# A change to a kernel

A Trainium2 kernel in raw Bass. Each change is traced through the code before it is run; then its result is given, and at the end why.

## The inputs

From the reference program:

~~~python
D_MODEL = 1024
BATCH = 1
SEQ = 256
DEPTH = 4
CHUNK = 64
N_MIXERS = 3
EPS = 1e-6
D_FF = 4 * D_MODEL
MEM_LEN = 256
X_HEADS = 4
X_HEAD_DIM = 256
X_WIDTH = X_HEADS * X_HEAD_DIM
SSM_D_INNER = 2 * D_MODEL
SSM_HEAD_DIM = 64
SSM_HEADS = SSM_D_INNER // SSM_HEAD_DIM
SSM_GROUPS = 8
SSM_HPG = SSM_HEADS // SSM_GROUPS
SSM_STATE = 128
SSM_CONV = 4
SSM_BC = SSM_GROUPS * SSM_STATE
SSM_CONV_DIM = SSM_D_INNER + 2 * SSM_BC
SSM_IN = SSM_D_INNER + SSM_CONV_DIM + SSM_HEADS + X_WIDTH
DIFF_HEADS = 8
DIFF_HEAD_DIM = 64
DIFF_V_DIM = 2 * DIFF_HEAD_DIM
DIFF_QK = DIFF_HEADS * 2 * DIFF_HEAD_DIM
DIFF_WIDTH = DIFF_HEADS * DIFF_V_DIM
DIFF_IN = 2 * DIFF_QK + DIFF_WIDTH + X_WIDTH
Q_BLOCK = 128
SGU_BLOCK = 128
SGU_GROUPS = 8
SGU_WIDTH = D_MODEL
SGU_GROUP_DIM = SGU_WIDTH // SGU_GROUPS
SGU_IN = 2 * SGU_WIDTH + X_WIDTH
N_SSM = (DEPTH + 2) // 3
N_DIFF = (DEPTH + 1) // 3
N_SGU = DEPTH // 3
kernel_name = 'hybrid_streaming_encoder_trunk'
~~~

The reference program's inputs, by name, type and shape:

~~~text
x: float32 [1, 256, 1024]
mem: float32 [1, 256, 1024]
norm_mix: float32 [4, 1024]
norm_ffn: float32 [4, 1024]
mem_norm: float32 [1024]
w_mem_kv: float32 [4, 1024, 2048]
xq_norm: float32 [4, 256]
xk_norm: float32 [4, 256]
w_ff1: float32 [4, 1024, 4096]
w_ff2: float32 [4, 4096, 1024]
w_in_ssm: float32 [2, 1024, 7200]
ssm_conv_w: float32 [2, 4, 4096]
ssm_conv_b: float32 [2, 4096]
ssm_dt_bias: float32 [2, 32]
ssm_a_log: float32 [2, 32]
ssm_d: float32 [2, 32]
ssm_gate_norm: float32 [2, 2048]
w_out_ssm: float32 [2, 3072, 1024]
w_in_diff: float32 [1, 1024, 4096]
diff_q_norm: float32 [1, 64]
diff_k_norm: float32 [1, 64]
diff_lq1: float32 [1, 64]
diff_lk1: float32 [1, 64]
diff_lq2: float32 [1, 64]
diff_lk2: float32 [1, 64]
diff_sub_norm: float32 [1, 128]
w_out_diff: float32 [1, 2048, 1024]
w_in_sgu: float32 [1, 1024, 3072]
sgu_v_norm: float32 [1, 1024]
sgu_w_s: float32 [1, 8, 128, 128]
sgu_b_s: float32 [1, 8, 128]
w_out_sgu: float32 [1, 2048, 1024]
~~~

## The kernel

This version passes the check below. Parts that the changes do not touch are left out, as marked.

~~~python
import math
from contextlib import ExitStack
import numpy as np
import concourse.bass as bass
from concourse import mybir
F32 = mybir.dt.float32
F32R = mybir.dt.float32r
I32 = mybir.dt.int32
ALU = mybir.AluOpType
ACT = mybir.ActivationFunctionType
AX = mybir.AxisListType
P = 128
D, SEQ, DEPTH, DFF = 1024, 256, 4, 4096
MEM = 256
TT = SEQ // P
XH, XD = 4, 256
DIN, SH, SG, SHD, SN, TAPS = 2048, 32, 8, 64, 128, 4
HPG = SH // SG
GW = DIN // SG
# ... lines 20 to 24 left out
COLS = 512
UK = 2
# ... lines 27 to 36 left out
_n = 0
for _name, _w in (("norm_mix", DEPTH * 8), ("norm_ffn", DEPTH * 8), ("mem_norm", 8), ("xq", DEPTH * 2), ("xk", DEPTH * 2),
                  ("conv_w", 2 * TAPS * 32), ("conv_b", 2 * 32), ("gate", 2 * 16), ("dq", 1), ("dk", 1), ("dsub", 1), ("b_s", 8)):
    PC[_name] = _n
    _n += _w
NPC = _n
RW = {"dt_bias": 0, "a_log": 64, "ssm_d": 128, "lq1": 192, "lk1": 256, "lq2": 320, "lk2": 384}
NRW = 448
CN = {"ident": 0, "upto": 128, "after": 256, "dist": 384, "sgu_mask": 384 + 384}
NCN = CN["sgu_mask"] + 128
# ... lines 47 to 54 stand in the diff
}
LATE = 2.0
class Job:
    def __init__(self, plan, banks, act, dve):
        self.banks, self.readers = banks, (act, dve)
        self.done = self.act = self.dve = 0
        self.before = []
        for b in banks:
            old = plan.last.get(b)
            if old is not None and old not in self.before:
# ... lines 65 to 67 left out
    def is_read(self):
        return self.done and (self.act or not self.readers[0]) and (self.dve or not self.readers[1])
    def finish(self, plan):
        plan.n_jobs += 1
        self.done = plan.n_jobs
# ... lines 73 to 76 left out
    def read_dve(self, plan):
        if self.readers[1]:
            plan.n_dve += 1
            self.dve = plan.n_dve
class Plan:
# ... lines 82 to 95 left out
    def step(self, kind, **kw):
        kw["kind"] = kind
        kw.setdefault("w", len(self.units))
        kw["low_later"] = self.low_later
        self.steps.append(kw)
        self.n[kind, "placed"] = self.n.get((kind, "placed"), 0) + 1
        a, d, p = COST.get(kind, (0, 0, 0))
        self.work(a, d, p)
        return kw
# ... lines 105 to 112 left out
        banks = (2 * self.pair, 2 * self.pair + 1)
        self.until(lambda: all(b not in self.last or self.last[b].is_read() for b in banks))
        return Job(self, banks, act, dve)
    def misc_job(self, act, dve, read=True):
        for _ in range(len(self.misc)):
            self.misc_at += 1
            bank = self.misc[self.misc_at % len(self.misc)]
            if bank not in self.last or self.last[bank].is_read():
                break
        job = Job(self, (bank,), act, dve)
        job.finish(self)
        if read:
            job.read_act(self)
            job.read_dve(self)
        return job
# ... lines 128 to 161 left out
    def unit(self, form, src, weight, job, first, last, part, at=None, nf=0, then=None):
# ... lines 163 to 189 left out
        job = self.misc_job(True, True)
# ... lines 191 to 229 left out
        job = self.stream_job(True, True)
        self.block("nat", src, weight, col, job, lambda: self.row_norm(job, groups, r, dst, 4 * n, gain))
    def plain(self, form, src, weight, col, evac, **kw):
        job = self.stream_job(True, False)
# ... lines 234 to 254 left out
        job = self.misc_job(True, True, read=False)
# ... lines 256 to 271 left out
        job = self.misc_job(True, True)
# ... lines 273 to 437 left out
    def ssm(self, i, l):
# ... lines 439 to 449 left out
        job = self.misc_job(False, True, read=False)
        job.done = 0
        self.n_jobs -= 1
        self.unit("dt", "hT", ("dt", l, 0), job, True, True, self.parts["hT"][3], then=lambda: self.spawn(self.dt_chain(i, l, job)))
        conv, xs_act, z_act = {}, {}, {}
        self.decay_act = None
        self.norm_ahead = True
        def silu(job, ft):
            yield 1, "conv"
            job.read_act(self)
            job.read_dve(self)
# ... lines 461 to 464 left out
            if ft < 16:
                yield 2 if ft == 4 else 1, "xs_turn"
                jobs = [self.misc_job(True, False) for _ in range(TT)]
                self.step("xs_turn", k=ft // 4, conv=conv[ft], jobs=jobs)
                xs_act[ft // 4] = jobs[-1].act
# ... lines 470 to 482 left out
        def gaps(g):
            while ("r", g) not in ready:
                yield 1
            self.step("ssd_gap", g=g, l=l, n=l * SG + g, decay=self.decay_act)
            ready["gap", g] = True
        def weighted(g):
            while g // 2 not in xs_act or ("gap", g) not in ready or (g and ("xd", g - 1) not in ready):
                yield 1
            self.step("ssd_xd", g=g, l=l, n=l * SG + g, xs=xs_act[g // 2], done_y=ready["y", g - 2] if g > 1 else 0)
            ready["xd", g] = True
        ready = {}
        def groups():
            yield from rows(0)
            self.spawn(rows(1))
# ... lines 497 to 511 stand in the diff
                    self.spawn(weighted(g + 1), 1)
                if g + 2 < SG:
                    self.spawn(rows(g + 2), 1)
# ... lines 515 to 529 stand in the diff
            self.step("yg_square", g=g, n=n)
            if g in (3, 5, 7):
                self.spawn(group_norm({3: (0, 1, 2, 3), 5: (4, 5), 7: (6, 7)}[g]), 1)
            yield 1
        def group_norm(gs):
            n = self.count("gn")
            self.step("group_r", what=SSM, n=n, first=gs[0] * TT, count=len(gs) * TT, squares=("yg_sq", l * SG + gs[-1] + 1))
            yield 2, "group_scale"
            for g in gs:
                k = self.count("mix")
                self.step("group_scale", g=g, gn=n)
                yield 1, "turn"
                self.parts["mix", g] = self.turn("mix", g, "act", (g, 8 + g), (g, 8 + g), ("gate", 16 * l + 2 * g), ("mix_new", k))
        for what, k in (("bc", 16), ("bc", 24), ("xs", 0), ("z", 0), ("xs", 1), ("bc", 20), ("z", 1), ("bc", 28), ("q", 0), ("xs", 2), ("z", 2),
# ... lines 544 to 554 left out
            elif what == "z":
                z_act[k] = self.plain("nat", "hT", w, k * COLS, "z", nb=k).act
# ... lines 557 to 567 left out
    def dt_chain(self, i, l, job):
        job.read_dve(self)
        self.step("dt", job=job)
        yield 1
        tj = self.misc_job(False, True)
        self.step("dt_turn", l=l, n=l + 1, dtT=job.dve, job=tj)
        yield 1
        self.step("dt_soft", l=l, n=l + 1, expa=self.n["expa"])
        yield 8
        job = self.misc_job(True, False)
        self.step("decay", n=l + 1, job=job)
        self.decay_act = job.act
    def diff(self, i, l):
# ... lines 581 to 587 left out
        def one(h):
# ... lines 589 to 592 left out
            jobs = [self.misc_job(False, True) for _ in range(2)]
            self.step("d_score", h=h, qk=max(self.ready["dq", h // 4], self.ready["dk", h // 4]), jobs=jobs)
            yield 1, "d_exp"
            self.step("d_exp", h=h)
# ... lines 597 to 610 left out
        def heads():
            for h in range(DH):
                while not self.turned(("dq", h // 4), ("dk", h // 4)) or h // 4 not in dv_act:
                    yield 1
                self.spawn(one(h))
                yield 4
# ... lines 617 to 645 left out
    def sgu(self, i, l):
# ... lines 647 to 666 left out
        def mixing():
            for half in range(2):
                jobs = []
                for t in range(TT):
                    jobs.append(self.misc_job(False, True))
                    self.step("sgu_mix", t=t, half=half, u_act=u_act[half], job=jobs[-1])
                    yield 1
                for m in range(2 * half, 2 * half + 2):
                    at = (2 * m, 2 * m + 1)
                    self.parts["mix", m] = self.turn("mix", m, "act", at, at, None, ("dve_free", jobs[-1].dve))
# ... lines 677 to 694 left out
def bass_trunk(nc, A, out):
# ... lines 696 to 698 left out
    with ctx:
        at = [-(-nc.sbuf_base // 64) * 64]
        def sb(name, shape, dt=F32, offset=None):
            size = -(-int(np.prod(shape[1:])) * (2 if dt == mybir.dt.bfloat16 else 4) // 32) * 32
            if offset is None:
                offset = at[0]
                at[0] += size
            return nc.alloc_sbuf_tensor_at(name, shape, dt, offset=offset)
# ... lines 707 to 724 left out
        consts = sb("consts_sb", [P, NCN])
        pc = sb("percol_sb", [P, NPC])
        o_rw = here()
        rw = sb("rows_sb", [P, NRW])
        st = sb("stats", [P, 272])
        nt = sb("nt", [P, TT, COLS])
        o_s1 = here()
        at[0] += 4096
        o_s2 = here()
# ... lines 734 to 741 stand in the diff
        assert here() <= nc.sbuf_usable_end, here() - nc.sbuf_usable_end
        bcT = sb("bcT", [P, 16, SEQ], F32, o_act)
        xs = sb("xs", [P, TT, DIN], F32, o_act + 24 * SEQ * 4)
        dqT = sb("dqT", [P, 8, SEQ], F32, o_act)
        dkT = sb("dkT", [P, 8, SEQ], F32, o_act + 8 * SEQ * 4)
        dv = sb("dv", [P, TT, D], F32, o_act + 24 * SEQ * 4)
        xp = sb("xp", [P, 2, 2 * SEQ], F32, o_hT)
        xpT = sb("xpT", [P, 2, 2 * SEQ], F32, o_hT + 4096)
        xsT = sb("xsT", [P, 4, SEQ], F32, o_s1)
        gap = [[sb("gap00", [P, HPG * P], F32, o_s2), sb("gap01", [P, HPG * P], F32, o_s2 + 2048)],
               [sb("gap10", [P, HPG * P], F32, o_act + 22 * SEQ * 4), sb("gap11", [P, HPG * P], F32, o_act + (24 + 22) * SEQ * 4)]]
        E = sb("E", [P, TT, HPG * P], F32, o_s2 + 4096)
# ... lines 754 to 775 left out
        expa, decay = stat(32), stat(64)
# ... lines 777 to 781 left out
        ps = ctx.enter_context(nc.psum_tensor("ps", [P, 8, 512], F32))
# ... lines 783 to 787 left out
        job_done, act_free, dve_free = sem("job_done"), sem("act_free"), sem("dve_free")
# ... lines 789 to 794 left out
        act_chain, dve_chain = sem("act_chain"), sem("dve_chain")
# ... lines 796 to 800 left out
        cs_out, gap_new, e_new, m_new, xdt_new, xw_new, yg_new, yg_sq = [sem(n) for n in ("cs_out", "gap_new", "e_new", "m_new", "xdt_new", "xw_new", "yg_new", "yg_sq")]
# ... lines 802 to 805 left out
        ready_sems = {"mem_in0": mem_in[0], "mem_in1": mem_in[1], "mem_in2": mem_in[2], "mem_in3": mem_in[3], "xn_new": xn_new, "mix_new": mix_new, "dve_free": dve_free}
        ident = consts[:, CN["ident"]:CN["ident"] + P]
        upto = consts[:, CN["upto"]:CN["upto"] + P]
        after = consts[:, CN["after"]:CN["after"] + P]
# ... lines 810 to 836 left out
        def _(sp):
# ... lines 838 to 877 left out
            sp.wait_ge(dve_free, plan.x_halves[0])
# ... lines 879 to 884 left out
        def _(pool):
# ... lines 886 to 908 left out
            def heads(a, n=HPG):
                return a.rearrange("p (h c) -> p h c", h=n)
# ... lines 911 to 923 left out
            for s in steps:
# ... lines 925 to 961 left out
                elif k == "ssd_xd":
# ... lines 963 to 965 left out
                    if s["done_y"]:
                        pool.wait_ge(job_done, s["done_y"])
# ... lines 968 to 975 left out
                elif k == "group_r":
                    pool.wait_ge({"yg_sq": yg_sq, "act_free": act_free, "sg_red": sg_red}[s["squares"][0]], s["squares"][1])
                    a, n = s["first"], s["count"]
                    rsqrt(r_y[:, a:a + n], ssy[:, a:a + n], {SSM: GW, DIFF: 2 * DHD, SGU: SGW}[s["what"]]).then_inc(gr_new, 1)
            lo_to(NU)
        @block.tensor
        def _(pe):
            def banks_free(job):
                for b in job.before:
                    if b.act:
                        pe.wait_ge(act_free, b.act)
                    if b.dve:
                        pe.wait_ge(dve_free, b.dve)
            def split(job):
                pe.wait_ge(act_free, job.act)
                pe.wait_ge(dve_free, job.dve)
# ... lines 992 to 997 left out
            for s in steps:
                k = s["kind"]
                if k == "mm":
# ... lines 1001 to 1009 left out
                    if u == 0:
                        pe.wait_ge(w_half, 1)
                        pe.wait_ge(w0_lo, 1)
                        for c in range(UK):
# ... lines 1014 to 1020 left out
                            for t in range(TT):
                                o, tok, n = ps[:, job.banks[t], :], slice(t * P, (t + 1) * P), slice(c * COLS, (c + 1) * COLS)
# ... lines 1023 to 1025 left out
                                mm = pe.matmul(o, al, w_hi_t[:, 0, n], start=False, stop=False)
                        mm.then_inc(w_used, 1)
# ... lines 1028 to 1031 left out
                    if s["form"] == "nat":
                        for t in range(TT):
                            o = ps[:, job.banks[t], :]
                            tok = slice(t * P, (t + 1) * P)
                            for c in range(UK):
# ... lines 1037 to 1040 left out
                                mm = pe.matmul(o, al, wh[:, n], start=False, stop=last and c == UK - 1)
                            if s.get("tail") and t == 0:
                                mm.then_inc(tail_done, 1)
                    elif s["form"] == "feat":
                        for c in range(UK):
                            ah, al = hi[:, s["at"][0][c], :], lo[:, s["at"][1][c], :]
                            for f in range(4):
# ... lines 1048 to 1050 left out
                                pe.matmul(o, wh[:, n], al, start=False, stop=False, skip_group_check=True)
                                mm = pe.matmul(o, wl[:, n], ah, start=False, stop=last and c == UK - 1, skip_group_check=True)
                    elif s["form"] == "wide":
                        for c in range(UK):
                            kt = s["at"][0][c]
                            for f in range(4):
                                o = ps[:, job.banks[f], :]
                                n = slice(c * COLS + f * P, c * COLS + (f + 1) * P)
                                pe.matmul(o.rearrange("p (a b) -> p a b", a=2), wh[:, n], hT2[:, :, kt, :], start=first and c == 0, stop=False,
                                          skip_group_check=True)
                        for c in range(UK):
                            kt = s["at"][0][c]
                            for f in range(4):
                                o = ps[:, job.banks[f], :]
                                n = slice(c * COLS + f * P, c * COLS + (f + 1) * P)
                                mm = pe.matmul(o[:, 0:SEQ], wl[:, n], hT2[:, 0, kt, :], start=False, stop=last and c == UK - 1,
                                               skip_group_check=True)
                    else:
                        o = ps[:, job.banks[0], 0:SEQ]
                        for kt in range(8):
                            n = slice(kt * P, (kt + 1) * P)
                            pe.matmul(o, wh[:, n], hi[:, kt, :], start=kt == 0, stop=False)
                            pe.matmul(o, wh[:, n], lo[:, kt, :], start=False, stop=False)
                            mm = pe.matmul(o, wl[:, n], hi[:, kt, :], start=False, stop=kt == 7)
                    mm.then_inc(w_used if plan.release[u][0] == "used" else job_done, 1)
                elif k == "turn":
                    banks_free(s["job"])
                    pe.wait_ge(ready_sems[s["ready"][0]], s["ready"][1])
                    src, m, b = src_view(s["src"]), s["m"], s["job"].banks[0]
                    for f in range(2):
                        for t in range(TT):
                            bf = 4 if s["src"] == "mem" and m == 0 and f else b
                            mm = pe.transpose(ps[:, bf, f * SEQ + t * P:f * SEQ + (t + 1) * P], src[:, t, (2 * m + f) * P:(2 * m + f + 1) * P], ident)
                    mm.then_inc(job_done, 1)
                    if s["src"] == "mem" and m == 0:
                        keep_busy(7)
                elif k == "nt_turn":
                    banks_free(s["job"])
                    pe.wait_ge(dve_free, s["nt"])
                    m, b = s["m"], s["job"].banks[0]
                    for f in range(2):
                        for t in range(TT):
                            mm = pe.transpose(ps[:, b, f * SEQ + t * P:f * SEQ + (t + 1) * P], nt[:, t, (2 * m + f) * P:(2 * m + f + 1) * P], ident)
                    mm.then_inc(job_done, 1)
                elif k == "dt_turn":
                    banks_free(s["job"])
                    pe.wait_ge(dve_free, s["dtT"])
                    for t in range(TT):
                        mm = pe.transpose(ps[:, s["job"].banks[0], t * SH:(t + 1) * SH], dtT[0:SH, t * P:(t + 1) * P], ident[0:SH, 0:SH])
                    mm.then_inc(job_done, 1)
                elif k == "decay":
                    banks_free(s["job"])
# ... lines 1103 to 1108 left out
                elif k == "xs_turn":
                    pe.wait_ge(conv_out, s["conv"])
                    for t, job in enumerate(s["jobs"]):
                        banks_free(job)
                        for f in range(4):
                            mm = pe.transpose(ps[:, job.banks[0], f * P:(f + 1) * P], xsT[:, f, t * P:(t + 1) * P], ident)
                        mm.then_inc(job_done, 1)
                elif k == "ssd_a":
                    g, n = s["g"], s["n"]
# ... lines 1118 to 1135 stand in the diff
                        pe.wait_ge(m_new, 2 * n + b + 1)
                        for h in range(HPG):
                            c0 = h * P - (h % 2) * SHD
# ... lines 1139 to 1149 stand in the diff
                    for m, job in enumerate(s["jobs"]):
                        banks_free(job)
                        r = slice(m * DHD, (m + 1) * DHD)
                        pe.matmul(ps[:, job.banks[0], 0:P], dqT[r, h, 0:P], dkT[r, h, 0:P], start=True, stop=True, skip_group_check=True)
                        pe.matmul(ps[:, job.banks[0], P:P + SEQ], dqT[r, h, P:2 * P], dkT[r, h, :], start=True, stop=True,
                                  skip_group_check=True).then_inc(job_done, 1)
                elif k == "d_turn":
                    h, job = s["h"], s["job"]
                    banks_free(job)
                    pe.wait_ge(d_a, h + 1)
                    a, b = dS[:, h % 2, 0, :], job.banks[0]
                    pe.transpose(ps[:, b, 0:P], a[:, 0:P], ident)
                    pe.transpose(ps[:, b, P:2 * P], a[:, P:2 * P], ident)
                    pe.transpose(ps[:, b, 2 * P:3 * P], a[:, 2 * P:3 * P], ident).then_inc(job_done, 1)
                elif k == "d_av":
                    h, job = s["h"], s["job"]
                    banks_free(job)
                    pe.wait_ge(act_free, s["dT"])
                    pe.wait_ge(act_free, s["dv"])
                    c, b = slice(h * P, (h + 1) * P), job.banks[0]
                    pe.matmul(ps[:, b, 0:P], daT[:, 0:P], dv[:, 0, c], start=True, stop=True, skip_group_check=True)
                    pe.matmul(ps[:, b, P:2 * P], daT[:, P:2 * P], dv[:, 0, c], start=True, stop=False, skip_group_check=True)
                    pe.matmul(ps[:, b, P:2 * P], daT[:, 2 * P:3 * P], dv[:, 1, c], start=False, stop=True,
                              skip_group_check=True).then_inc(job_done, 1)
                elif k == "sgu_mix":
                    t, half, job = s["t"], s["half"], s["job"]
                    banks_free(job)
                    pe.wait_ge(sg_w, 1)
                    pe.wait_ge(sg_v, 1)
                    for q in range(4):
                        g = 4 * half + q
                        mm = pe.matmul(ps[:, job.banks[0], q * P:(q + 1) * P], wsT[:, g, :],
                                       mix[:, t, D + g * P:D + (g + 1) * P], start=True, stop=True, skip_group_check=True)
                    mm.then_inc(job_done, 1)
                elif k == "x_score":
                    banks_free(s["job"])
                    pe.wait_ge(act_free, s["qk"])
                    for t in range(TT):
                        for c in range(2):
                            mm = pe.matmul(ps[:, s["job"].banks[0], t * MEM:(t + 1) * MEM], qT[:, 2 * s["h"] + c, t * P:(t + 1) * P],
                                           kT[:, 2 * s["h"] + c, :], start=c == 0, stop=c == 1, skip_group_check=True)
                    mm.then_inc(job_done, 1)
                elif k == "x_turn":
                    banks_free(s["job"])
                    pe.wait_ge(x_pn, s["n"] + 1)
                    p = xp[:, s["n"] % 2, :]
                    for c in range(2):
                        for t in range(TT):
                            mm = pe.transpose(ps[:, s["job"].banks[0], c * SEQ + t * P:c * SEQ + (t + 1) * P],
                                              p[:, t * MEM + c * P:t * MEM + (c + 1) * P], ident)
                    mm.then_inc(job_done, 1)
                elif k == "x_out":
                    banks_free(s["job"])
# ... lines 1203 to 1205 left out
                    for c in range(2):
                        for mt in range(2):
                            e0 = s["h"] * XD + c * P
                            mm = pe.matmul(ps[:, s["job"].banks[0], c * SEQ:(c + 1) * SEQ], v[:, mt, e0:e0 + P],
                                           pT[:, mt * SEQ:(mt + 1) * SEQ], start=mt == 0, stop=mt == 1, skip_group_check=True)
                    mm.then_inc(job_done, 1)
        @block.scalar
        def _(act):
# ... lines 1214 to 1219 left out
            def cast_to(n):
                while cast[0] < min(n, NU):
# ... lines 1222 to 1227 left out
                    if u == 0:
                        act.activation(w_hi_t[:, 0, COLS:UNIT], raw[:, 0, COLS:UNIT], ACT.Copy).then_inc(w_hi, 1)
                    else:
                        act.activation(w_hi_t[:, u % RING, :], raw[:, u % RING, :], ACT.Copy).then_inc(w_hi, 1)
# ... lines 1232 to 1239 left out
            act.activation(junk[:, 0:P], ident, ACT.Copy).then_inc(act_chain, 1)
# ... lines 1241 to 1243 left out
            act.activation(w_hi_t[:, 0, 0:COLS], raw[:, 0, 0:COLS], ACT.Copy).then_inc(w_half, 1)
            act.wait_ge(gain_in, 16)
            for s in steps:
# ... lines 1247 to 1260 left out
                elif k == "ssq":
# ... lines 1262 to 1265 left out
                    else:
# ... lines 1267 to 1270 left out
                        if s["x_dve"]:
                            act.wait_ge(dve_free, s["x_dve"])
# ... lines 1273 to 1279 left out
                elif k == "turn":
                    job, hi, g = s["job"], T[s["dst"]][0], gains(s)
                    b = job.banks[0]
                    act.wait_ge(job_done, job.done)
# ... lines 1284 to 1289 left out
                elif k == "nt_turn":
                    dst = {"kT": kT, "qT": qT, "dq": dqT, "dk": dkT}[s["dst"]]
                    act.wait_ge(job_done, s["job"].done)
                    if s["dst"] == "qT":
                        i = s["gain"][1]
                        for f in range(2):
                            ins = act.activation(dst[:, s["tile"] + f, :], ps[:, s["job"].banks[0], f * SEQ:(f + 1) * SEQ], ACT.Copy,
                                                 scale=gx16[:, 2 * i + f:2 * i + f + 1])
                    else:
                        ins = act.activation(dst[:, s["tile"]:s["tile"] + 2, :].rearrange("p a b -> p (a b)"), ps[:, s["job"].banks[0], :], ACT.Copy,
                                             scale=gq8 if s["dst"] == "dq" else 1.0)
                    ins.then_inc(act_free, 1)
                elif k == "norm_sq":
                    job = s["job"]
                    act.wait_ge(job_done, job.done)
                    for t in range(TT):
                        if s["groups"] == 2:
                            for q in range(2):
                                c = slice(q * SEQ, (q + 1) * SEQ)
# ... lines 1309 to 1313 left out
                elif k == "evac":
                    job, e = s["job"], s["evac"]
                    c = slice(s["nb"] * COLS, (s["nb"] + 1) * COLS)
                    dst = {"v": v, "dv": dv, "z": mix, "gelu": mix}[e]
                    f = {"v": ACT.Copy, "dv": ACT.Copy, "z": ACT.Silu, "gelu": ACT.Gelu}[e]
                    scale = scale_of(s) if e != "z" else lambda t: 1.0
                    act.wait_ge(job_done, job.done)
# ... lines 1321 to 1323 left out
                elif k == "conv":
                    job, h = s["job"], s["half"]
                    dst = xsT if s["ft"] < 16 else bcT[:, s["ft"] - 16:s["ft"] - 12, :]
                    act.wait_ge(job_done, job.done)
# ... lines 1328 to 1332 left out
                elif k == "silu":
                    dst = xsT[:, :, :] if s["ft"] < 16 else bcT[:, s["ft"] - 16:s["ft"] - 12, :]
                    act.wait_ge(dve_free, s["dve"])
# ... lines 1336 to 1339 left out
                elif k == "decay":
                    act.wait_ge(job_done, s["job"].done)
                    b = s["job"].banks[0]
                    act.activation(decay[:, :].rearrange("p (a c) -> p a c", a=2), ps[:, b, 0:P].rearrange("p (a c) -> p a c", a=2)[:, :, 0:SH], ACT.Exp)
                    act.wait_ge(setup_done, 2)
                    act.activation(cs[:, :], ps[:, b, SH:3 * SH], ACT.Copy)
                    act.activation(csT[0:TT * SH, :], ps[0:TT * SH, b, P:2 * P], ACT.Copy).then_inc(act_free, 1)
                    act.wait_ge(act_free, s["job"].act)
                    act.dma_start(cs_rows[s["n"] - 1], csT[0:TT * SH, :]).then_inc(cs_out, 16)
                elif k == "xs_turn":
                    for t, job in enumerate(s["jobs"]):
                        act.wait_ge(job_done, job.done)
                        act.activation(xs[:, t, s["k"] * COLS:(s["k"] + 1) * COLS], ps[:, job.banks[0], :], ACT.Copy).then_inc(act_free, 1)
                elif k == "ssd_a":
                    jobs = s["jobs"]
                    n = s["n"]
                    for b in range(TT):
                        if s["done_y"][b]:
# ... lines 1358 to 1369 stand in the diff
                        ins = act.activation(junk[:, 0:GW], mix[:, t, s["g"] * GW:(s["g"] + 1) * GW], ACT.Square,
                                             accum_out=ssy[:, TT * s["g"] + t:TT * s["g"] + t + 1])
                        if t == 0:
                            link(ins)
                    ins.then_inc(yg_sq, 1)
                    act.wait_ge(yg_sq, s["n"] + 1)
                elif k == "group_scale":
                    act.wait_ge(gr_new, s["gn"])
                    for t in range(TT):
                        m = mix[:, t, s["g"] * GW:(s["g"] + 1) * GW]
                        ins = act.activation(m, m, ACT.Copy, scale=r_y[:, TT * s["g"] + t:TT * s["g"] + t + 1])
                    ins.then_inc(mix_new, 1)
                elif k == "d_exp":
# ... lines 1383 to 1390 left out
                elif k == "d_turn":
                    act.wait_ge(job_done, s["job"].done)
                    act.activation(daT[:, :], ps[:, s["job"].banks[0], 0:384], ACT.Copy).then_inc(act_free, 1)
                elif k == "d_av":
                    h, job = s["h"], s["job"]
                    act.wait_ge(job_done, job.done)
                    for t in range(TT):
                        r = drs[:, 4 * (h % 2) + 2 * t:4 * (h % 2) + 2 * t + 1]
                        o = ps[:, job.banks[0], t * P:(t + 1) * P]
                        act.activation(mix[:, t, h * P:(h + 1) * P], o, ACT.Copy, scale=r)
# ... lines 1401 to 1406 left out
                elif k == "sgu_sq":
                    act.wait_ge(act_free, s["v_act"])
                    for t in range(TT):
                        c = slice(D + s["nb"] * COLS, D + (s["nb"] + 1) * COLS)
                        ins = act.activation(qT[:, 4 * s["nb"] + 2 * t:4 * s["nb"] + 2 * t + 2, :].rearrange("p a b -> p (a b)"), mix[:, t, c], ACT.Square)
                    ins.then_inc(sg_sq, 1)
                elif k == "x_exp":
                    n = s["n"]
                    act.wait_ge(dve_free, s["job"].dve)
# ... lines 1416 to 1420 left out
                elif k == "x_turn":
                    act.wait_ge(job_done, s["job"].done)
                    act.activation(xpT[:, s["n"] % 2, :], ps[:, s["job"].banks[0], :], ACT.Copy).then_inc(act_free, 1)
                elif k == "x_out":
                    act.wait_ge(job_done, s["job"].done)
                    t0 = CROSS0 + 2 * s["h"]
                    act.activation(act_hi[:, t0:t0 + 2, :].rearrange("p a b -> p (a b)"), ps[:, s["job"].banks[0], :], ACT.Copy).then_inc(act_free, 1)
                elif k == "relu2":
                    job, r = s["job"], rf[s["nf"] % 2]
                    act.wait_ge(job_done, job.done)
# ... lines 1431 to 1437 left out
                elif k == "ff_split":
                    act.wait_ge(ff_r, s["nf"])
                    t0 = 4 * s["b"] % 24
                    act.activation(act_hi[:, t0:t0 + 4, :].rearrange("p a b -> p (a b)"), rf[s["nf"] % 2][:, :], ACT.Copy).then_inc(ff_hi, 1)
            cast_to(NU)
        @block.vector
        def _(dve):
# ... lines 1445 to 1451 left out
            def heads(a, n=HPG):
                return a.rearrange("p (h c) -> p h c", h=n)
# ... lines 1454 to 1469 left out
            for s in steps:
# ... lines 1471 to 1498 left out
                elif k == "turn":
# ... lines 1500 to 1514 left out
                    ins.then_inc(dve_free, 1)
# ... lines 1516 to 1519 left out
                elif k == "norm_mul":
# ... lines 1521 to 1525 left out
                    for t in range(TT):
                        y, p = heads(nt[:, t, :], ng), heads(ps[:, job.banks[t], :], ng)
# ... lines 1528 to 1532 left out
                    ins.then_inc(dve_free, 1)
                elif k == "conv":
                    job, h = s["job"], s["half"]
                    dst = xsT if s["ft"] < 16 else bcT[:, s["ft"] - 16:s["ft"] - 12, :]
# ... lines 1537 to 1547 left out
                    if h:
                        ins.then_inc(dve_free, 1)
                elif k == "dt":
                    dve.wait_ge(job_done, s["job"].done)
                    dve.tensor_copy(dtT[0:SH, :], ps[0:SH, s["job"].banks[0], 0:SEQ]).then_inc(dve_free, 1)
                elif k == "dt_turn":
                    dve.wait_ge(rows_in, 16)
                    dve.wait_ge(job_done, s["job"].done)
                    raw_dt, acc, big = dts[0], dts[5], dts[6]
                    bias = rw[:, RW["dt_bias"] + SH * s["l"]:RW["dt_bias"] + SH * (s["l"] + 1)].unsqueeze(1).to_broadcast([P, TT, SH])
                    dve.tensor_tensor(heads(acc, TT), heads(ps[:, s["job"].banks[0], 0:2 * SH], TT), bias, ALU.add).then_inc(dve_free, 1)
                    dve.wait_ge(dve_free, s["job"].dve)
                    link(dve.tensor_scalar(big, acc, 0.0, None, ALU.max))
                    dve.scalar_tensor_tensor(out=raw_dt, in0=acc, scalar=-1.0, in1=acc, op0=ALU.mult, op1=ALU.max).then_inc(dt_abs, 1)
                elif k == "dt_soft":
# ... lines 1563 to 1565 left out
                elif k == "ssd_gap":
                    g, n = s["g"], s["n"]
                    dve.wait_ge(act_free, s["decay"])
                    dve.wait_ge(gap_in[n % 2], 32 * (n // 2 + 1))
                    for b in range(TT):
                        for h in range(HPG):
                            c, at_h = b * SH + HPG * g + h, gap[n % 2][b][:, h * P:(h + 1) * P]
                            ins = dve.tensor_scalar(at_h, at_h, cs[:, c:c + 1], 0.0, ALU.subtract, ALU.min)
                        ins.then_inc(gap_new, 1)
                elif k == "ssd_a":
                    jc = s["jobs"]["C"]
                    dve.wait_ge(job_done, jc.done)
                    dve.tensor_tensor(cbm[:, :, :], ps[:, jc.banks[0], 0:2 * P].rearrange("p (t c) -> p t c", t=TT),
                                      upto.unsqueeze(1).to_broadcast([P, TT, P]), ALU.mult).then_inc(dve_free, 1)
                elif k == "ssd_m":
                    g = s["g"]
                    dve.wait_ge(act_free, s["decay"])
                    dve.wait_ge(xdt_new, s["n"] + 1)
                    dve.tensor_tensor(heads(xw[:, :]), heads(xdt[:, g % 2, 0, :]), over(decay[:, HPG * g:HPG * (g + 1)], HPG, SHD), ALU.mult)\
                        .then_inc(xw_new, 1)
# ... lines 1586 to 1592 stand in the diff
                    for b in range(TT):
                        c = xs[:, b, g * GW:(g + 1) * GW]
                        job = jobs["Y", b]
                        dve.wait_ge(job_done, job.done)
                        y = ps[:, job.banks[0], :].rearrange("p (h c) -> p h c", h=HPG)[:, :, 0:SHD]
                        dve.tensor_tensor(heads(c), y, heads(c), ALU.add).then_inc(dve_free, 1)
                        dve.wait_ge(dve_free, job.dve)
                elif k == "ssd_o":
                    g, job = s["g"], s["job"]
                    dve.wait_ge(job_done, job.done)
                    dve.tensor_tensor(heads(yo[:, :]), heads(ps[:, job.banks[0], 0:GW]),
                                      over(decay[:, SH + HPG * g:SH + HPG * (g + 1)], HPG, SHD), ALU.mult).then_inc(dve_free, 1)
                    dve.wait_ge(dve_free, job.dve)
                    c = xs[:, 1, g * GW:(g + 1) * GW]
                    link(dve.tensor_tensor(c, c, yo[:, :], ALU.add))
                    dve.wait_ge(act_free, s["z_act"])
                    for b in range(TT):
                        c, m = xs[:, b, g * GW:(g + 1) * GW], mix[:, b, g * GW:(g + 1) * GW]
                        ins = dve.tensor_tensor(m, m, c, ALU.mult)
                    ins.then_inc(yg_new, 1)
                elif k == "o_scale":
                    dve.wait_ge(gr_new, s["gn"])
                    for t in range(TT):
                        m = heads(mix[:, t, s["half"] * COLS:(s["half"] + 1) * COLS], 4)
# ... lines 1617 to 1619 left out
                elif k == "d_score":
                    h = s["h"]
                    dve.wait_ge(consts_in, 16)
                    for m, job in enumerate(s["jobs"]):
                        dve.wait_ge(job_done, job.done)
                        ins = dve.scalar_tensor_tensor(out=dS[:, h % 2, m, :], in0=dist, scalar=2.0 ** -(h + 1), in1=ps[:, job.banks[0], 0:384],
                                                       op0=ALU.mult, op1=ALU.add)
                        ins.then_inc(dve_free, 1)
                        dve.wait_ge(dve_free, job.dve)
# ... lines 1629 to 1631 left out
                elif k == "d_norm":
# ... lines 1633 to 1643 left out
                    for t, c in ((0, slice(0, P)), (1, slice(P, 384))):
# ... lines 1645 to 1647 left out
                elif k == "sgu_mask":
                    dve.wait_ge(consts_in, 16)
                    dve.wait_ge(sg_in, 32)
                    dve.tensor_tensor(wsT[:, :, :], wsT[:, :, :], sgu_mask.unsqueeze(1).to_broadcast([P, SGG, P]), ALU.mult).then_inc(sg_w, 1)
                elif k == "sgu_red":
# ... lines 1653 to 1655 left out
                    dve.tensor_reduce(ssy[:, 8 * nb:8 * nb + 8], heads(sq, 8), AX.X, ALU.add).then_inc(sg_red, 1)
# ... lines 1657 to 1665 left out
                elif k == "sgu_mix":
                    t, half, job = s["t"], s["half"], s["job"]
                    dve.wait_ge(act_free, s["u_act"])
                    dve.wait_ge(job_done, job.done)
# ... lines 1670 to 1674 left out
                    ins.then_inc(dve_free, 1)
                elif k == "x_score":
                    n = s["n"]
                    dve.wait_ge(job_done, s["job"].done)
                    q = 2 * (n % 2)
                    dve.tensor_reduce(xnb[:, q:q + 2], ps[:, s["job"].banks[0], :].rearrange("p (t m) -> p t m", t=TT), AX.X, ALU.max,
                                      negate=True).then_inc(dve_free, 1)
# ... lines 1682 to 1692 left out
                elif k == "x_out":
                    dve.wait_ge(act_free, s["job"].act)
                    t0 = CROSS0 + 2 * s["h"]
                    dve.tensor_tensor(act_lo[:, t0:t0 + 2, :].rearrange("p a b -> p (a b)"), ps[:, s["job"].banks[0], :],
                                      act_hi[:, t0:t0 + 2, :].rearrange("p a b -> p (a b)").bitcast(F32), ALU.subtract).then_inc(dve_free, 1)
                elif k == "relu2":
# ... lines 1699 to 1705 left out
                    ins.then_inc(dve_free, 1)
                    dve.wait_ge(dve_free, job.dve)
# ... lines 1708 to 1713 left out
                elif k == "x_add":
# ... lines 1715 to 1718 left out
                    if not tail:
                        dve.wait_ge(job_done, job.done)
                    for t in range(TT):
                        if tail and t == 0:
                            dve.wait_ge(tail_done, 1)
                        elif tail:
                            dve.wait_ge(job_done, job.done)
# ... lines 1726 to 1732 left out
                    if not tail:
                        ins.then_inc(dve_free, 1)
# ... lines 1735 to 1778 left out
~~~

## The check

Each version is built for the chip and then run in the instruction-level simulator with its race detector on. The run must end, and the outputs must be finite and agree with the reference within bounds. A version can fail by a data race, a semaphore race, a deadlock, NaN or inf, wrong values, a read of memory that it has not written, or a refusal by the build. The simulator fills memory that was never written with NaN and refuses most reads of bytes that still belong to an earlier tile.

## Change 1, to the kernel above

~~~diff
--- before.py
+++ after.py
@@ -47,8 +47,8 @@
 COST = {
     "turn": (0.85, 0.9, 0.45), "nt_turn": (0.85, 0, 0.45), "norm_sq": (1.9, 0, 0), "norm_red": (0, 1.2, 0), "norm_r": (0, 0, 0), "norm_mul": (0, 1.45, 0),
     "evac": (1.2, 0, 0), "conv": (1.0, 2.7, 0), "silu": (1.1, 0, 0), "xs_turn": (1.2, 0, 0.9), "dt": (0, 0.4, 0), "dt_turn": (0.3, 0.7, 0.2),
-    "dt_soft": (0, 0.8, 0), "decay": (0.3, 0, 0.4), "ssd_gap": (0, 1.7, 0), "ssd_xd": (0, 0, 0), "ssd_a": (1.5, 0.6, 0.55), "ssd_m": (0, 1.8, 0), "ssd_b": (0.4, 0.85, 2.15),
-    "ssd_o": (0, 1.7, 0.43), "yg_square": (1.2, 0, 0), "group_scale": (0.8, 0, 0), "d_score": (0, 2.6, 1.3), "d_exp": (2.0, 0, 0), "d_norm": (0, 1.9, 0),
+    "dt_soft": (0, 0.8, 0), "decay": (0.3, 0, 0.4), "ssd_gap": (0, 1.7, 0), "ssd_xd": (0, 0, 0), "ssd_a": (1.5, 0.6, 0.65), "ssd_m": (0, 1.8, 0), "ssd_b": (0, 0.85, 2.2),
+    "ssd_o": (0, 1.7, 0), "yg_square": (1.2, 0, 0), "group_scale": (0.8, 0, 0), "d_score": (0, 2.6, 1.3), "d_exp": (2.0, 0, 0), "d_norm": (0, 1.9, 0),
     "d_turn": (0.5, 0, 0.34), "d_av": (1.2, 0, 0.64), "o_scale": (0, 1.4, 0), "x_score": (0, 0.7, 1.72), "x_exp": (1.3, 0, 0), "x_norm": (0, 0.9, 0),
     "x_turn": (0.6, 0, 0.45), "x_out": (0.6, 0.7, 1.72), "relu2": (1.3, 2.6, 0), "ff_split": (1.06, 1.23, 0), "ssq": (1.5, 0, 0), "xn": (0, 1.5, 0),
     "x_add": (0, 1.5, 0), "sgu_sq": (1.2, 0, 0), "sgu_red": (0, 1.2, 0), "sgu_scale": (0, 1.0, 0), "sgu_mix": (0, 1.0, 0.86), "sgu_mask": (0, 1.2, 0),
@@ -497,15 +497,14 @@
             yield 2
             yield from gaps(0)
             yield from weighted(0)
-            done_y = (0, 0)
+            done_y = (0, 0, 0)
             for g in range(SG):
                 n = l * SG + g
                 yield 1, "ssd_a"
                 while ("gap", g) not in ready or ("xd", g) not in ready or 16 + g // 4 * 4 not in conv or 24 + g // 4 * 4 not in conv:
                     yield 1
                 jobs = {}
-                jobs["C"] = self.misc_job(False, True)
-                jobs["B"] = self.misc_job(True, False)
+                jobs["C"] = self.misc_job(True, True)
                 self.step("ssd_a", g=g, l=l, n=n, conv=max(conv[16 + g // 4 * 4], conv[24 + g // 4 * 4]), jobs=jobs, done_y=done_y)
                 if g + 1 < SG:
                     self.spawn(gaps(g + 1))
@@ -515,15 +514,15 @@
                 yield 1, "ssd_m"
                 self.step("ssd_m", g=g, n=n, jobs=jobs, decay=self.decay_act)
                 yield 2, "ssd_b"
-                bn = jobs["B"].act
-                jobs = {q: self.misc_job(q == "H", q != "H") for q in ("H", ("Y", 0), ("Y", 1))}
-                done_y = (jobs["Y", 0].done, jobs["Y", 1].done)
+                cb10 = jobs["C"].act
+                jobs = {q: self.misc_job(False, True) for q in (("Y", 0), ("Y", 1), "O")}
+                done_y = (jobs["Y", 0].done, jobs["Y", 1].done, jobs["O"].done)
                 ready["y", g] = done_y[1]
-                self.step("ssd_b", g=g, n=n, bn=bn, jobs=jobs)
+                self.step("ssd_b", g=g, n=n, cb10=cb10, jobs=jobs)
                 yield 1, "ssd_o"
                 while g // 2 not in z_act:
                     yield 1
-                self.step("ssd_o", g=g, n=n, h_act=jobs["H"].act, z_act=z_act[g // 2], job=self.misc_job(False, True))
+                self.step("ssd_o", g=g, n=n, z_act=z_act[g // 2], job=jobs["O"])
                 self.spawn(square(g), 1)
         def square(g):
             n = l * SG + g
@@ -734,8 +733,7 @@
         at[0] += 8192
         xdt = sb("xdt", [P, 2, TT, GW])
         xw = sb("xw", [P, GW])
-        hst = xw
-        Bn = sb("Bn", [P, P])
+        cb10 = sb("cb10", [P, P])
         cbm = sb("cbm", [P, TT, P])
         yo = cbm[:, :, :].rearrange("p t c -> p (t c)")
         junk = sb("junk", [P, GW], mybir.dt.bfloat16)
@@ -1118,18 +1116,11 @@
                     jobs = s["jobs"]
                     banks_free(jobs["C"])
                     pe.wait_ge(conv_out, s["conv"])
-                    for t in range(TT):
-                        tok = slice(t * P, (t + 1) * P)
-                        mm = pe.matmul(ps[:, jobs["C"].banks[0], tok], bcT[:, g, tok], bcT[:, 8 + g, tok], start=True, stop=True, skip_group_check=True)
-                    mm.then_inc(job_done, 1)
-                    banks_free(jobs["B"])
-                    pe.transpose(ps[:, jobs["B"].banks[0], 0:P], bcT[:, g, 0:P], ident).then_inc(job_done, 1)
+                    c = jobs["C"].banks[0]
+                    pe.matmul(ps[:, c, 0:P], bcT[:, g, P:2 * P], bcT[:, 8 + g, P:2 * P], start=True, stop=True, skip_group_check=True)
+                    pe.matmul(ps[:, c, P:3 * P], bcT[:, g, 0:P], bcT[:, 8 + g, :], start=True, stop=True, skip_group_check=True).then_inc(job_done, 1)
                 elif k == "ssd_b":
                     g, n, jobs = s["g"], s["n"], s["jobs"]
-                    banks_free(jobs["H"])
-                    pe.wait_ge(xw_new, n + 1)
-                    pe.wait_ge(act_free, s["bn"])
-                    pe.matmul(ps[:, jobs["H"].banks[0], 0:GW], Bn[:, :], xw[:, :], start=True, stop=True).then_inc(job_done, 1)
                     for b in range(TT):
                         job = jobs["Y", b]
                         banks_free(job)
@@ -1139,11 +1130,10 @@
                             mm = pe.matmul(ps[:, job.banks[0], c0:c0 + P], E[:, b, h * P:(h + 1) * P],
                                            xdt[:, g % 2, b, (h // 2) * P:(h // 2 + 1) * P], start=True, stop=True, skip_group_check=True)
                         mm.then_inc(job_done, 1)
-                elif k == "ssd_o":
-                    g, job = s["g"], s["job"]
-                    banks_free(job)
-                    pe.wait_ge(act_free, s["h_act"])
-                    pe.matmul(ps[:, job.banks[0], 0:GW], bcT[:, 8 + g, P:2 * P], hst[:, :], start=True, stop=True).then_inc(job_done, 1)
+                    banks_free(jobs["O"])
+                    pe.wait_ge(xw_new, n + 1)
+                    pe.wait_ge(act_free, s["cb10"])
+                    pe.matmul(ps[:, jobs["O"].banks[0], 0:GW], cb10[:, :], xw[:, :], start=True, stop=True).then_inc(job_done, 1)
                 elif k == "d_score":
                     h = s["h"]
                     pe.wait_ge(act_free, s["qk"])
@@ -1358,12 +1348,10 @@
                             act.wait_ge(job_done, s["done_y"][b])
                         act.wait_ge(gap_new, TT * n + b + 1)
                         act.activation(E[:, b, :], gap[n % 2][b][:, :], ACT.Exp).then_inc(e_new, 1)
-                    act.wait_ge(job_done, jobs["B"].done)
-                    act.activation(Bn[:, :], ps[:, jobs["B"].banks[0], 0:P], ACT.Copy).then_inc(act_free, 1)
-                elif k == "ssd_b":
-                    job = s["jobs"]["H"]
-                    act.wait_ge(job_done, job.done)
-                    act.activation(hst[:, :], ps[:, job.banks[0], 0:GW], ACT.Copy).then_inc(act_free, 1)
+                    act.wait_ge(dve_free, jobs["C"].dve)
+                    if s["done_y"][2]:
+                        act.wait_ge(job_done, s["done_y"][2])
+                    act.activation(cb10[:, :], ps[:, jobs["C"].banks[0], 2 * P:3 * P], ACT.Copy).then_inc(act_free, 1)
                 elif k == "yg_square":
                     act.wait_ge(yg_new, s["n"] + 1)
                     for t in range(TT):
@@ -1586,7 +1574,7 @@
                     for b in range(TT):
                         dve.wait_ge(dve_free, s["jobs"]["C"].dve)
                         dve.wait_ge(e_new, TT * s["n"] + b + 1)
-                        dve.tensor_tensor(heads(E[:, b, :]), heads(E[:, b, :]), cbm[:, b, :].unsqueeze(1).to_broadcast([P, HPG, P]), ALU.mult)\
+                        dve.tensor_tensor(heads(E[:, b, :]), heads(E[:, b, :]), cbm[:, 1 - b, :].unsqueeze(1).to_broadcast([P, HPG, P]), ALU.mult)\
                             .then_inc(m_new, 1)
                 elif k == "ssd_b":
                     g, jobs = s["g"], s["jobs"]
~~~

### Trace

1. The diff, in order.
- COST: new planner costs for `ssd_a`, `ssd_b` and `ssd_o`.
- `groups()`: `done_y` grows to three entries. Job "B" goes and "C" becomes `misc_job(True, True)`. Job "H" goes and job "O" is made with Y0 and Y1 at `ssd_b`. `ssd_o` reuses `jobs["O"]`.
- Buffers: `hst` (an alias of `xw`) and `Bn` go; `cb10` [P, P] takes the place of `Bn`.
- PE `ssd_a`: one matmul into cols 0:P and one into P:3P of the C bank.
- PE `ssd_b`: the H matmul goes and the O matmul is added at the end. PE `ssd_o` goes.
- ACT: the Bn and hst copies go and a cb10 copy is added, with waits on C.dve and `done_y[2]`.
- DVE `ssd_m`: `cbm[:, 1 - b, :]`.

2. Algebra and layout. The first matmul puts B-block 1 by C-block 1 in cols 0:128. The second puts B-block 0 by all of C in cols 128:384, so 128:256 is block (0,0) and 256:384 is B0 by C1. DVE `ssd_a` still multiplies `0:2*P` by `upto` into cbm, so cbm[0] is block 1 and cbm[1] is block 0. With `1 - b`, b=0 takes slot 1 and b=1 takes slot 0, which is the right pairing. cb10[s, t] is the score of source s in block 0 with target t in block 1. As lhsT it gives sum over s of cb10[s, t]·xw[s, :], which equals the old C·(Bᵀ·xw). Shapes are [128,128] by [128,256] into 256 columns. Values agree.

3. PSUM limits. 384 fp32 is 1536 B of a 2 KiB bank. Does the second `start=True` spoil the first result? The Trainium skill's PSUM page says that such a start clears bits and leaves data, and neither group accumulates further. Closed.

4. C bank, two readers. DVE reads after `job_done` and increments `dve_free`. ACT reads after `act.wait_ge(dve_free, jobs["C"].dve)`, so the two engines never read the bank together. `banks_free` makes the next writer wait for both counts. Both reads belong to the `ssd_a` step, so their planned numbers match the queue order.

5. cb10 lifetime. ACT writes it in `ssd_a` of group g+1 after `job_done >= done_y[2]`, the O matmul of group g. PE reads it after `act_free >= s["cb10"]`. At g=0 the zero skips the wait; in the first SSM layer nothing earlier read it, and in a later one the previous O matmul is far back, with later `job_done` values waited on by ACT. No conflict shows.

6. Removed waits. PE's H wait on `xw_new` moves to O. The old WAR of hst over xw is gone with hst. DVE rewrites `xw` in `ssd_m` of g+1 after `ssd_o` of g waited `job_done` for O, so PE has finished reading. The removed `act_free` on `h_act` guarded only hst.

7. `job_done` numbering. The planner finishes Y0, Y1, O in that order, and PE increments Y0, Y1, O in the `ssd_b` branch. These agree.

8. `dve_free` numbering. `misc_job` with `read=True` calls `read_dve` at once: `plan.n_dve += 1; self.dve = plan.n_dve`. Say C of this group is already done and the count is 100. At `ssd_b`, Y0 gets 101, Y1 gets 102, O gets 103. DVE's `ssd_b` branch increments twice, reaching 102. The third increment is in the `ssd_o` branch: `dve.tensor_tensor(heads(yo...)...).then_inc(dve_free, 1)`. Is `ssd_o` placed right after `ssd_b`? The code between is `yield 1, "ssd_o"` and `while g // 2 not in z_act: yield 1`. Other generators can place steps there: `silu` with its conv steps, `turn`, `norm_mul`, `x_score`, `x_out`. The old code called `misc_job(False, True)` inside the `self.step("ssd_o", ...)` call, so number and placement coincided; `dt_chain` and `silu` also call `read_dve` at their step.

9. A gap followed by hand. Let a second conv half be placed between, as X. X gets dve 104. On the DVE queue the order is Y0 (101), Y1 (102), X (103), then ssd_o's multiply (104). In `ssd_o` the line `dve.wait_ge(dve_free, job.dve)` asks for 103, which X already met. The next instruction, `link(dve.tensor_tensor(c, c, yo[:, :], ALU.add))`, reads `yo` with no completed wait on the multiply that writes it. The Vector page of the Trainium skill states that a same-engine read after write is not made safe by queue order or DRAIN. Could `link` cover it? Its body is left out, but it takes the instruction after it is built and is used with `dve_chain`; here it is given the add itself, so what it increments or waits for comes too late for the add's read. This is a race on `yo`.

10. The same slip on PSUM. A later user of O's bank does `pe.wait_ge(dve_free, 103)`, also met by X. PE can write the bank before DVE's multiply has read it. The planner regards O as read from `ssd_b` onward, since `is_read` looks at `done` and `dve` only, so the bank may be handed out early.

11. Can it stop instead? X's consumer waits for 104, reached only after `ssd_o`. ACT's `silu` uses `act.wait_ge(dve_free, s["dve"])`. If silu and another DVE step needing later ACT work both fall in the gap, or `z` evac comes after that silu, the engines lock. Likewise O's bank reused inside the gap by the first DVE step makes PE wait for 103 while DVE waits for PE. These need a longer gap than step 9.

12. Does any gap hold an increment? The scheduler body is left out, so the placements cannot be listed. There are 8 groups in each of 2 SSM layers, each with at least one yield, beside streams of conv, q and gate work. All 16 gaps being free of DVE increments is unlikely.

13. Weighing. Arithmetic, bank layout, cb10 and xw close. The open fault is O's `dve_free` number, taken at `ssd_b` and paid at `ssd_o`. One intervening increment suffices for the unordered read of `yo`; a deadlock needs a more particular interleaving and ranks second. The forecast is a data race, first on `yo` or on O's bank.

Verdict before the run: it fails with a data race (chance of passing: 14 in 100).

### Result

The version failed with a data race.

~~~text
RaceCondition: Single-core race (core 0)
READ(cbm_70) without proper synchronization with prior op WRITE(cbm_70) which is DVE instruction #150, but this READ is only synchronized with DVE instructions through #148.
Prior Instruction I-18646 : DVE TensorTensor wait:S[job_done]>=30 out=[dt.float32@cbm_70_set:[[256, 128], [1, 256]]] in=[dt.float32@ps_set+2560:[[4096, 128], [1, 256]], dt.float32@stats_65_set+229:[[272, 128], [1, 4], [0, 64]]] op=AluOpType.mult  update:S[dve_free]++1
Current Instruction I-18648 : DVE TensorTensor wait:S[dve_free]>=19 out=[dt.float32@xs_73_set+2048:[[4096, 128], [1, 256]]] in=[dt.float32@xs_73_set+2048:[[4096, 128], [1, 256]], dt.float32@cbm_70_set:[[256, 128], [1, 256]]] op=AluOpType.add  update:S[dve_chain]++1
~~~

## Trying a fix

Steps 8 and 9 found it: the prior TensorTensor (#150, `ps_set+2560`) is the O multiply writing `yo`, an alias of `cbm_70`; the add waits only for `dve_free` 19, covered through #148. O's DVE number must be taken where `ssd_o` is placed; the bank stays unread until then.

~~~diff
--- before.py
+++ after.py
@@ -516,5 +516,5 @@
                 yield 2, "ssd_b"
                 cb10 = jobs["C"].act
-                jobs = {q: self.misc_job(False, True) for q in (("Y", 0), ("Y", 1), "O")}
+                jobs = {q: self.misc_job(False, True, read=q != "O") for q in (("Y", 0), ("Y", 1), "O")}
                 done_y = (jobs["Y", 0].done, jobs["Y", 1].done, jobs["O"].done)
                 ready["y", g] = done_y[1]
@@ -523,4 +523,5 @@
                 while g // 2 not in z_act:
                     yield 1
+                jobs["O"].read_dve(self)
                 self.step("ssd_o", g=g, n=n, z_act=z_act[g // 2], job=jobs["O"])
                 self.spawn(square(g), 1)
~~~

With `read_dve` called just before the `ssd_o` step, number and queue place agree again, for `yo`, for O's bank and for every DVE step placed in the gap. `job_done` numbers stay Y0, Y1, O. The new risk is that O's bank counts as unread through the gap: if every misc bank were unread, the plan would have no read bank to reuse. Other jobs already use `read=False`, so a pass is likely. Chance of passing: 84 in 100.

The patched version passed the check.

The pass bears out steps 8 and 9: with O's number taken beside `ssd_o`, the check finds no race; the patched version was not run on a chip. This cures the fault and keeps the whole change, adding no wait of its own. It gives up early reuse of O's bank in the plan. The jobs C, Y0 and Y1 have no yield before their step, so they need no such mend.

## Why change 1 failed

A planned semaphore number holds only if numbers are taken in the order in which the engine increments. The rule comes from the code: `read_dve` counts up once per planned read, and `then_inc(dve_free, 1)` once per placed one. Before the change `misc_job` was called inside the `self.step("ssd_o", ...)` call, so the two coincided.

A chip would be exposed too: the Vector engine page of the Trainium skill reports stale tails in a same-engine read after write with no effective semaphore. That harm was not run here.

The trace in hindsight. Steps 8 and 9 decided it. One clause of step 11 does not follow from the wait for `z_act`: that a `z` evac placed after that `silu` locks the engines. In `ssd_o` the multiply that increments `dve_free` comes before `dve.wait_ge(act_free, s["z_act"])`, so that wait does not hold back the count that `silu` waits for. Step 12 rested on the left-out scheduler body and called 16 gaps without increments unlikely; the result shows that at least one held such an increment. Step 9 inferred `link` from its use, and the printed `dve_chain` update on the add agrees. Step 10's early reuse of O's PSUM bank follows from the same number, but the message does not name it. The patched version does not have it, since `is_read` stays false until `read_dve` is called beside `ssd_o`. The failing run ended on the race, so it does not show whether step 11's deadlocks could follow.

To carry over. When a change allocates a job earlier than the step that reads it, check that its planned semaphore number is still taken in the order of the reading engine's increments. A yield between taking the number and placing the step is a fault where another step that increments the same semaphore can be placed in it.
